# A change to a kernel

A Trainium2 kernel in Tile. Each change is traced through the code before it is run; then its result is given, and at the end why.

## The inputs

From the reference program:

~~~python
D_MODEL = 1024
BATCH = 1
SEQ = 512
DEPTH = 1
GRID_W = 64
CTX_LEN = 256
EPS = 1e-6
MLA_HEADS = 4
MLA_Q_LORA = 256
MLA_KV_LORA = 128
MLA_NOPE = 128
MLA_ROPE = 64
MLA_V = 128
MLA_WIDTH = MLA_HEADS * MLA_V
ROPE_BASE = 10000.0
ATTN_BLOCK = 128
HG_HEADS = 4
HG_K = 128
HG_V = 64
HG_WIDTH = HG_HEADS * HG_V
HG_CHUNK = 64
FN_GROUPS = 4
FN_GROUP_DIM = 64
FN_WIDTH = FN_GROUPS * FN_GROUP_DIM
MIX_WIDTH = MLA_WIDTH + HG_WIDTH + FN_WIDTH
FFN_HIDDEN = -(-8 * D_MODEL // (3 * 256)) * 256
O_CQ = 0
O_CKV = O_CQ + MLA_Q_LORA
O_KR = O_CKV + MLA_KV_LORA
O_HQ = O_KR + MLA_ROPE
O_HFF = O_HQ + HG_HEADS * HG_K
O_HFB = O_HFF + HG_HEADS * HG_K
O_HI = O_HFB + HG_HEADS * HG_K
O_HG = O_HI + HG_WIDTH
O_FN = O_HG + HG_WIDTH
IN_WIDTH = O_FN + FN_WIDTH
DEPTH_2 = 2
D_FF = 4 * D_MODEL
NORM_EPS = 1e-6
N_EVEN = (DEPTH_2 + 1) // 2
N_ODD = DEPTH_2 // 2
GDN_HEADS = 8
GDN_HEAD_DIM = 64
GDN_WIDTH = GDN_HEADS * GDN_HEAD_DIM
GDN_CONV = 4
GDN_CHUNK = 64
SC_CONV = 3
NSA_HEADS = 16
def setup_inputs(seed=0):
    out = dict(first_inputs(seed))
    for name, value in second_inputs(seed + 1).items():
        if name != "x":
            out[name + "_2"] = value
    return out
def setup_inputs(seed=0):
    import zlib
    import numpy as np
    out = dict(_drawn_inputs(seed))
    spreads = {}
    factors = {'norm1_g': 4.46,
     'q_norm_g': 8.0,
     'kv_norm_g': 8.0,
     'hg_norm_g': 7.572,
     'mix_norm_2': 38.477,
     'mlp_norm_2': 200.0,
     'final_norm_2': 190.141,
     'ev_o_norm_2': 200.0,
     'od_cmp_pos_2': 200.0,
     'norm2_g': 8.0,
     'od_cmp_k_w1_2': 23.272,
     'od_cmp_k_w2_2': 23.176,
     'od_w_in_2': 8.0,
     'od_cmp_v_w1_2': 8.0,
     'od_cmp_v_w2_2': 8.0,
     'od_w_out_2': 8.0}
    for name, (base, spread) in spreads.items():
        noise = np.random.default_rng([zlib.crc32(name.encode()), seed]).standard_normal(out[name].shape)
        drawn = base * np.exp(spread * noise) if base else spread * noise
        out[name] = jnp.asarray(drawn.astype(out[name].dtype))
    for name, factor in factors.items():
        out[name] = (out[name] * factor).astype(out[name].dtype)
    return out
~~~

## The kernel

This version passes the check below. Parts that the changes do not touch are left out, as marked.

~~~python
# ... lines 1 to 5 stand in the diff
from concourse import mybir
F32 = mybir.dt.float32
F32R = mybir.dt.float32r
U32 = mybir.dt.uint32
I32 = mybir.dt.int32
AF = mybir.ActivationFunctionType
OP = mybir.AluOpType
AX = mybir.AxisListType
PSUM = bass.MemoryType.PSUM
D = 1024
T = 512
# ... lines 17 to 42 left out
NCST = _cst_cols()
NCST2 = _cst2_cols()
TAB = ["mcos", "msin"]
class Body:
    def __init__(self, tc, I, O, dbg=None, stop=None):
        self.tc, self.nc, self.I, self.O = tc, tc.nc, I, O
        self.dbg = dbg or {}
        self.stop = stop
        self.side, self.ticks, self.done = [], 1, set()
    def pool(self, name, bufs, **k):
        return self.es.enter_context(self.tc.tile_pool(name=name, bufs=bufs, reuse_waits="tile", **k))
    def tags(self, **k):
        for n, bufs in k.items():
            self.pools[n] = self.pool(n, bufs)
    def psum(self, **k):
        for n, bufs in k.items():
            self.pools[n] = self.pool(n, bufs, space=PSUM)
    def t(self, tag, shape, dtype=F32, name=None):
        return self.pools[tag].tile(list(shape), dtype, name=name or tag, tag=tag)
    def sm(self, shape, dtype=F32, name="sm"):
        return self.psm_.tile(shape, dtype, name=name, tag="sm")
    def bank(self, shape=(128, 512), name="bk", tag="b"):
        return self.pools[tag].tile(list(shape), F32, name=name, tag=tag)
    def bank2(self, shape=(128, 1024), name="bb"):
        return self.pools["bb"].tile(list(shape), F32, name=name, tag="bb")
    def debug(self, name, ap, dst=None):
        if name in self.dbg:
            d = self.O[name] if dst is None else dst(self.O[name])
            self.nc.sync.dma_start(d, ap)
    def split(self, hi, lo, src):
        self.nc.scalar.copy(hi, src)
        self.nc.vector.tensor_tensor(lo, src, hi.bitcast(F32), OP.subtract)
    def wload(self, name, idx, kt, w, eng=None):
        nc = self.nc
        n = kt * w
        self.tick()
        raw = self.praw.tile([128, n], F32, name="raw", tag="raw")
        nc.sync.dma_start(raw, self.I[name][idx])
        hi = self.phi.tile([128, n], F32R, name="whi", tag="whi")
        lo = self.plo.tile([128, n], F32R, name="wlo", tag="wlo")
        nc.scalar.copy(hi, raw)
        (eng or nc.vector).tensor_tensor(lo, raw, hi.bitcast(F32), OP.subtract)
        return hi.rearrange("p (k w) -> p k w", k=kt), lo.rearrange("p (k w) -> p k w", k=kt)
    def tick(self):
        for _ in range(self.ticks):
            if self.side:
                self.side.pop(0)()
# ... lines 90 to 94 left out
    def fmg(self, out, W, c0, cn, h, cols=slice(None)):
        wh, wl = W
        kt = wh.shape[1]
        for k in range(kt):
            self.mm3(out, wh[:, k, c0:c0 + cn], wl[:, k, c0:c0 + cn], h[0](k)[:, cols], h[1](k)[:, cols],
                     k == 0, k == kt - 1)
            yield
    def fm(self, *a, **k):
# ... lines 103 to 109 stand in the diff
            try:
                d = next(e[1])
                e[0] = d if isinstance(d, str) else n + d
            except StopIteration:
                self.lights.remove(e)
        def force():
            light(next(e for e in self.lights if due(e, True)))
        with self.tc.manual_schedule(engines={mybir.EngineType.PE}):
            for need in heavy:
                n += 1
                for e in list(self.lights):
                    if due(e):
                        light(e)
                while need and need not in self.done:
# ... lines 124 to 135 stand in the diff
        nc = self.nc
        nc.vector.tensor_scalar(v, ss, 1.0 / n, 1e-6, op0=OP.mult, op1=OP.add)
        nc.vector.tensor_scalar(r.bitcast(I32), v.bitcast(I32), -0.5, float(0x5f3759df), op0=OP.mult, op1=OP.add)
        for _ in range(3):
            nc.vector.tensor_tensor(a, r, r, OP.mult)
# ... lines 141 to 143 left out
    def rsq_sm(self, ss, n, w):
        t = self.prs.tile([128, 3, 8], F32, name="rs", tag="rs")
        return self.rsq(ss, n, *[t[:, i, :w] for i in range(3)])
    def by_token(self, out, sq, n=1, sel=None):
        w = sq(0).shape[1] // 128
        sel = self.ones[:, 0:1] if sel is None else sel
# ... lines 150 to 154 left out
    def spread(self, out, r, D, lhs=None):
        w = r.shape[1]
        lhs = self.ones if lhs is None else lhs
        self.nc.vector.tensor_tensor(D.rearrange("p (t i) -> p t i", t=w), self.ident[:, None, :].to_broadcast([128, w, 128]),
                                     r[:, :, None].to_broadcast([128, w, 128]), OP.mult)
# ... lines 160 to 162 left out
    def vcol(self, n, i=None):
        v, (o, w) = (self.vec, VEC[n]) if n in VEC else (self.vec2, VEC2[n])
        return v[:, o:o + w] if i is None else v[:, o + i:o + i + 1]
    def phase(self):
        st = ExitStack()
        self.es = st
        return st
    def run(self):
        with ExitStack() as es:
            self.es = es
            self.pools = {}
            self.pc = self.pool("cst", 1)
# ... lines 175 to 177 left out
            self.psm_ = self.pool("sm", 12)
            self.prs = self.pool("rs", 2)
            self.tags(s=12, w=5)
            for ph in (self.block1, self.ffn1, self.gdn, self.mlp0, self.nsa, self.mlp1):
                if ph == self.ffn1:
                    self.pn = self.pool("pn", 1)
                    cst2 = self.pn.tile([128, NCST2], F32, name="cst2")
                    self.nc.sync.dma_start(cst2, self.I["cst2"])
                    self.vec2 = self.pn.tile([128, NV2], F32, name="vec2")
# ... lines 187 to 192 stand in the diff
                    return
    def block1(self):
        self.tags(hp0=3, hp1=3, hw0=4, hw1=4, st0=3, st1=3, fc=2, V=2, o=4)
        self.p1 = self.pool("p1", 1)
        outer = self.es
        with self.phase():
            self.psum(b=2, hb0=1, hb1=1, bb=2)
            self.block1_in(self.start())
        with self.phase():
            self.psum(b=2, bb=3)
# ... lines 203 to 205 left out
    def mod_piece(self, pm, g, k, half):
        nc = self.nc
        raw = self.praw.tile([128, 1024], F32, name="raw", tag="raw")
        c = g * 2048 + half * 1024
        nc.sync.dma_start(raw, self.I["w_mod"][k * 128:(k + 1) * 128, c:c + 1024])
        for j in range(2):
            q = 32 * (2 * half + j)
            nc.tensor.matmul(pm[q:q + 32, :], self.cs[:, k, :], raw[:, j * 512:(j + 1) * 512], start=k == 0, stop=k == 7)
    def mod_turn(self, pm, g):
        nc = self.nc
        sm = self.t("w", [128, 512], name="mods")
        nc.vector.tensor_copy(sm, pm)
        pt = self.bank((128, 4, 128), name="pmt")
# ... lines 219 to 225 left out
    def start(self):
        nc, I = self.nc, self.I
        self.vec = self.pc.tile([128, NV], F32, name="vec")
        nc.sync.dma_start(self.vec, I["vec"])
        xt, ct = [self.t("s", [128, 4, 512]) for _ in range(2)], self.t("s", [128, 8, 256])
# ... lines 231 to 234 left out
        self.cs = self.p1.tile([128, 8, 32], F32, name="cs")
# ... lines 236 to 240 left out
        self.ident = c("ident")
# ... lines 242 to 277 left out
        G = self.p1.tile([128, 8, 2], F32, name="G1")
# ... lines 279 to 297 left out
    def block1_in(self, modulate_ctx):
# ... lines 299 to 302 left out
        def gates(d, blk):
            F, FC = self.t("s", [128, 4, 4, 128], name="F"), self.t("fc", [128, 2, 4, 128])
            for m in range(4):
                W = self.wload("w_in", blk + m, 8, 128)
# ... lines 307 to 312 left out
        def project(blk, h, evac):
            W = self.wload("w_in", blk, 8, 128)
            z = self.bank(name="z")
            self.fm(z, W, 0, 128, h)
            evac(z)
# ... lines 318 to 322 left out
        def token_major(blk, n, evac):
            W = [self.wload("w_tm", blk + i, 4, 256) for i in range(2)]
            for t in range(n):
                z = self.bank(name="zt")[:, :256]
                for i in range(2):
                    self.tm(z, W[i], self.hx if t < 4 else self.hc, slice((t % 4) * 128, (t % 4) * 128 + 128),
                            k0=4 * i, last=i == 1)
                evac(t, z)
        def latent():
            t = self.t("s", [128, 2, 768], name="ckv")
            self.ckv, self.kr = t[:, 0], t[:, 1]
            for m, dst in ((0, self.ckv), (1, self.kr)):
                W = self.wload("w_in", 12 + m, 8, 128)
# ... lines 336 to 367 left out
    def hg_levels(self, d, KB, QA, F, n, score):
# ... lines 369 to 372 left out
        for l in range(7):
# ... lines 374 to 377 left out
            nb = n * 64 // m
# ... lines 379 to 394 left out
        pt = self.bank((128, 4, 128), name="kbt", tag=f"hb{d}")
        for h in range(4):
            nc.tensor.transpose(pt[:, h], KBc[:, h], self.ident)
        kt = self.t(f"hw{d}", [128, 4, 128], name="kt")
# ... lines 399 to 415 left out
        S = None
        for c in ((0, 1), (1, 0))[d]:
            S = self.hg_advance(d, KC[:, c], self.V(4 + c), Tt[:, c], S)
        F, Q = flat(F4), flat(self.Q)
# ... lines 420 to 487 left out
        cat = self.t("s", [128, 2, 2, 512], F32R, name="cat")
# ... lines 489 to 525 left out
        W = self.wload("w_fourier", 0, 2, 256)
        cat = self.t("s", [128, 2, 2, 512], F32R, name="cat")
# ... lines 528 to 539 left out
    def mla_prepare(self):
# ... lines 541 to 547 left out
        ss = self.bank2(name="ss")
# ... lines 549 to 562 left out
        KS = self.t("s", [128, 2, 768], F32R, name="KS")
        KS = [KS[:, 0], KS[:, 1]]
        self.split(KS[0], KS[1], self.kr)
        q = [lambda k: qn[:, 0, k], lambda k: qn[:, 1, k]]
        W = self.wload("w_uqr", 0, 2, 256)
        QS = self.t("s", [128, 4, 512], F32R, name="QS")
# ... lines 569 to 579 left out
        self.kvn, self.qn, self.KS, self.QS = kvn, q, KS, QS
    def mla(self):
        nc = self.nc
        kvn, q, KS, QS = self.kvn, self.qn, self.KS, self.QS
        W = self.wload("w_ukv", 0, 1, 1024)
# ... lines 585 to 592 left out
        def head(h):
            K = self.t("s", [128, 2, 768], F32R, name="KN")
# ... lines 595 to 601 left out
            QN = QNs[-1][:, h % 2]
# ... lines 603 to 607 left out
        for h in range(4):
            if h % 2 == 0:
                cat = self.t("s", [128, 2, 2, 512], F32R, name="cat")
                self.cat_at.append([cat[:, 0], cat[:, 1]])
            K, QN = nxt
# ... lines 613 to 615 left out
    def mla_head(self, h, K, KS, QN, QS, mV, ohi, olo):
        nc = self.nc
        scale = 1.0 / math.sqrt(192.0)
        for qt in range(4):
            t = slice(qt * 128, qt * 128 + 128)
            S = self.bank2(name="S")
# ... lines 622 to 628 left out
            P = self.t("hp0", [128, 768], name="P")
# ... lines 630 to 632 left out
            pt = S.rearrange("p (j t) -> p j t", j=8)
            for j in range(6):
                nc.tensor.transpose(pt[:, j], P[:, j * 128:(j + 1) * 128], self.ident)
            PT = self.t("hp1", [128, 6, 128], name="PTs")
# ... lines 637 to 641 left out
    def block1_out(self):
        nc = self.nc
        self.cat = [lambda k, i=i: (self.cat_at[k // 2][i] if k < 4 else (self.cat_hg, self.cat_fn)[k // 2 - 2][i])[:, k % 2]
                    for i in range(2)]
# ... lines 646 to 650 left out
        for m in range(8):
            W = self.wload("w_out", m, 8, 128)
# ... lines 653 to 657 left out
        ps = self.bank2(name="ss")[:, :512]
# ... lines 659 to 661 left out
        G = self.pc.tile([128, 8], F32, name="G2")
# ... lines 663 to 681 left out
    def mlp(self, groups, hidden, down, evac):
# ... lines 683 to 687 left out
        def go_down(c, hid):
            for q in range(4):
                W = self.wload(*down(c, q), 256)
# ... lines 691 to 702 left out
    def prenorm(self, k, acc):
# ... lines 704 to 706 left out
        nc.vector.scalar_tensor_tensor(self.h[1](k), x, g, self.h[0](k).bitcast(F32), op0=OP.mult, op1=OP.subtract)
        for a, s in acc:
            self.sumsq(a, x, k, 1.0 if s is None else s[:, k:k + 1])
    def nt(self, name):
        return self.pn.tile([128, 512], F32, name=name, tag=name)
    @property
    def rB(self):
        for _ in self.rB_steps():
            pass
        return self._rB
    def rB_steps(self):
        if callable(self._rB):
# ... lines 719 to 725 stand in the diff
            self.done.add("rB")
        self._rB = f
    def spread_sb(self, ps, r, name):
        self.spread(ps, r, self.nt("rv"))
        t = self.nt(name)
        self.nc.scalar.copy(t, ps)
        return t
    def ffn1(self):
        nc = self.nc
        self.psum(b=2, c=4, ss=2)
        acc = [self.nt("acc"), self.nt("rv")]
        g = self.pc.tile([128, 8], F32, name="G3")
        nc.vector.tensor_tensor(g, self.vcol("fng"), self.vcol("mixn")[:, :8], OP.mult)
        groups = [[20, 21]] + [list(range(i, i + 4)) for i in range(0, 20, 4)]
        def hidden(j, hi, lo):
            z = [self.bank(name="gu", tag="c") for _ in range(2)]
            if j == groups[0][0]:
                W = [self.wload("w_gu", 2 * j + i, 8, 128) for i in range(2)]
# ... lines 744 to 746 left out
            else:
                for i in range(2):
                    self.fm(z[i], self.wload("w_gu", 2 * j + i, 8, 128), 0, 128, self.h)
# ... lines 750 to 761 left out
        def f():
            ps = self.bank(name="ss", tag="g")
            s0, s1 = self.by_token(ps, lambda k: acc[0]), self.by_token(ps[:, 4:], lambda k: acc[1])
            r = self.rsq_sm(s0, D, 4)
            v = self.sm([128, 4])
            nc.vector.tensor_tensor(v, r, r, OP.mult)
            nc.vector.tensor_tensor(v, v, s1, OP.mult)
            rB = self.rsq_sm(v, D, 4)
            nc.vector.tensor_tensor(rB, rB, r, OP.mult)
            yield 8
            self._rB = self.spread_sb(ps, rB, "rB")
            self.done.add("rB")
            yield "f2"
            ps = self.bank(name="rs", tag="g")
            self.spread(ps, r, self.t("w", [128, 512], name="rv"))
            rx = self.nt("acc")
            nc.scalar.copy(rx, ps)
            for k in range(8):
                nc.vector.scalar_tensor_tensor(self.x(k), self.x(k), self.vcol("fng", k), rx, op0=OP.mult, op1=OP.mult)
        self._rB = f
    def gdn(self):
        nc = self.nc
        self.tags(cv=2, p=8, t2=5, l=5, S=1)
        self.psum(b=2, g=3, sc=2, lv=1)
        self.pv = self.pool("vv", 1)
        self.wq, self.half, self.ke, self.cb, self.cat = [], [], [], [], []
        def heavy():
            yield from self.front_first()
            for n in "z0 z1 f1 z2 f2 z3 f3 s0 s1 s2 s3".split():
                yield from {"f": self.front, "z": self.silu_z, "s": self.short_conv}[n[0]](int(n[1]))
            self.done.add("h")
            yield "r0"
            self.cats = [lambda k, i=i: (self.cb[i] if k < 4 else self.cat[i])[:, k % 4] for i in range(2)]
            yield from self.mix_part("ev_out", self.cats)
# ... lines 796 to 812 left out
    def mix_part(self, w, c):
        for m in range(8):
            z = self.bank(name="z")
            yield from self.fmg(z, self.wload(w, m, 6, 128), 0, 128, c)
            self.nc.vector.tensor_tensor(self.x(m), self.x(m), z, OP.add)
    def mix_out(self, w, c, layer, n=1):
        nc = self.nc
        acc = self.nt("acc")
        for m in range(8):
            if m % n == 0:
                W = self.wload(*w(m))
            z = self.bank(name="z")
            self.fm(z, W, m % n * 128, 128, c)
            nc.vector.tensor_tensor(self.x(m), self.x(m), z, OP.add)
            self.debug(f"x2m_{layer}", self.x(m), lambda o: o[:, m])
            if m == 0:
                self.gains(self.vcol("mlpn")[:, 8 * layer:8 * layer + 8])
            self.prenorm(m, [(acc, None)])
        self.norm_of(acc)
    def sv(self, n, name):
        return self.pv.tile([128, n], F32, name=name, tag=name)
    def narrow(self, name, w, out, tag="b"):
        nc = self.nc
        raw = self.praw.tile([128, 8, w], F32, name="raw", tag="raw")
        nc.sync.dma_start(raw, self.I[name][0].rearrange("p (k w) -> p k w", k=8))
        W = self.phi.tile([128, 8, 2, w], F32R, name="whi", tag="whi")
        self.split(W[:, :, 0], W[:, :, 1], raw)
        z = self.bank(name="zn", tag=tag)[:2 * w]
        for k in range(8):
            for i in range(2):
                nc.tensor.matmul(z, W[:, k].rearrange("p i w -> p (i w)"), self.h[i](k), start=k + i == 0, stop=k + i == 8)
            yield 1
        yield "rB"
        t = self.t("w", [128, 512], name="nw")[:2 * w]
        nc.vector.tensor_tensor(t, z, self.rB[:2 * w], OP.mult)
        yield 2
        pt = self.bank((128, 4, 128), name="nt", tag=tag)
        for k in range(4):
            nc.tensor.transpose(pt[:, k, :2 * w], t[:, k * 128:(k + 1) * 128], self.ident[:2 * w, :2 * w])
        c = out.shape[2]
        nc.scalar.copy(out, pt[:, :, :c])
        nc.vector.tensor_tensor(out, out, pt[:, :, w:w + c], OP.add)
# ... lines 855 to 868 left out
        nc.scalar.activation(e, e, AF.Exp, scale=-1.0)
# ... lines 870 to 912 left out
    def spawn(self, g):
        self.lights.append([0, g])
# ... lines 915 to 960 left out
        def turn(src, n="tr"):
            pt = self.bank(name=n, tag="g")
            for t in range(4):
                c = slice(t * 128, t * 128 + 128)
                nc.tensor.transpose(pt[:, c], src[:, c], self.ident)
            return pt
        ss = self.sv(16, f"ss{p % 2}").rearrange("p (i c) -> p i c", i=2)
# ... lines 968 to 985 left out
        kb, qs, qg = [self.t("t2", [128, 512], name=n) for n in ("kb", "qs", "qg")]
# ... lines 987 to 995 left out
        pt = turn(qg)
# ... lines 997 to 1028 left out
        MC, Y, X, V = L
# ... lines 1030 to 1056 left out
        ps = self.bank((128, 16, 32), name="lv", tag="lv")
# ... lines 1058 to 1066 left out
        ps = self.bank((128, 16, 32), name="lv", tag="lv")
# ... lines 1068 to 1080 left out
    def scan(self, hf):
# ... lines 1082 to 1087 left out
        kn, U, Y, A = tok(KN), tok(VB), MT.rearrange("p b (a t i) -> p b a t i", a=2, t=4),             AT.rearrange("p b (a t i) -> p b a t i", a=2, t=4)
# ... lines 1089 to 1115 left out
        O = tok(MT)
        S = self.t("S", [128, 2, 2, 64])
        nc.gpsimd.memset(S, 0.0)
        for c in range(8):
# ... lines 1120 to 1127 left out
            if c < 7:
                su = self.bank((128, 2, 64), name="su", tag="sc")
# ... lines 1130 to 1158 left out
    def readout(self, hf):
        nc = self.nc
        O = self.half[hf][2]
        ss = self.sv(16, f"os{hf}")
# ... lines 1163 to 1171 left out
        for pr in range(2):
# ... lines 1173 to 1175 left out
            pt = self.bank(name="oT", tag="g")
# ... lines 1177 to 1205 left out
    def mlp2(self, layer, finish):
        nc = self.nc
        def hidden(j, hi, lo):
            W = self.wload("w_up", 32 * layer + j, 8, 128)
# ... lines 1210 to 1221 left out
    def mlp0(self):
        self.psum(b=2, c=5)
        acc = []
        def finish(m):
            self.debug("x2_1", self.x(m), lambda o: o[:, m])
            if m == 0:
                acc.append(self.nt("acc"))
                self.gains(self.vcol("mixn")[:, 8:])
            self.prenorm(m, [(acc[0], None)])
        self.mlp2(0, finish)
        self.norm_of(acc[0])
    def mlp1(self):
        nc = self.nc
        self.psum(b=2, c=5)
        self.tags(out=2)
        acc = []
        def finish(m):
            x = self.x(m)
            if m == 0:
                acc.append(self.nt("acc"))
            self.sumsq(acc[0], x, m)
            nc.scalar.activation(x, x, AF.Copy, scale=self.vcol("fn2", m))
        self.mlp2(1, finish)
        ss = self.bank((128, 4), name="ss")
        r = self.rsq_sm(self.by_token(ss, lambda k: acc[0]), D, 4)
        for t in range(4):
            o = self.t("out", [128, 1024])
            for i in range(2):
                pt = self.bank((128, 4, 128), name="xt", tag="c")
                for k in range(4):
                    nc.tensor.transpose(pt[:, k], self.x(4 * i + k)[:, t * 128:(t + 1) * 128], self.ident)
                d = o[:, 512 * i:512 * i + 512]
                src = pt.rearrange("p k c -> p (k c)")
                if i:
                    nc.scalar.activation(d, src, AF.Copy, scale=r[:, t:t + 1])
                else:
                    nc.vector.tensor_scalar(d, src, r[:, t:t + 1], None, op0=OP.mult)
# ... lines 1259 to 1266 stand in the diff
        self.c3 = lambda n: c3[:, CST3[n][0]:CST3[n][0] + CST3[n][1]]
# ... lines 1268 to 1364 stand in the diff
    def nsa_rope(self, x):
        nc = self.nc
        y, t = [self.t("w", [128, 512], name=n) for n in ("ry", "rt")]
        nc.vector.stream_shuffle(y, x, [i ^ 8 if i < 16 else i for i in range(32)])
        nc.gpsimd.tensor_tensor(t, x, self.tab[:, 0], OP.mult)
        nc.gpsimd.tensor_tensor(y, y, self.tab[:, 1], OP.mult)
        nc.vector.tensor_tensor(t, t, y, OP.add)
        return t
    def nsa_query(self, x):
        nc = self.nc
        t = self.nsa_rope(x)
        Q = []
        for a in range(2):
            q = self.t("qs", [128, 512], F32R, name="QS")
            r, o = slice(64 * a, 64 * a + 64), slice(64 - 64 * a, 128 - 64 * a)
            nc.scalar.copy(q[r], t[r])
            nc.vector.tensor_tensor(q[o], t[r], q[r].bitcast(F32), OP.subtract)
            Q.append(q)
# ... lines 1383 to 1400 stand in the diff
                w1 = self.praw.tile([128, 4, 256], F32, name="w1", tag="raw")
                nc.sync.dma_start(w1, self.I["w_c1"][4 * i + q].rearrange("p (k c) -> p k c", k=4))
                for k in range(4):
                    j = 4 * q + k
                    x = self.t("w", [128, 4, 31], name="blk")
# ... lines 1406 to 1496 stand in the diff
        W = W[:, order]
    K, N = W.shape
    out = []
    for k0 in range(0, K, kt * 128):
        for n0 in range(0, N, w):
            out.append(W[k0:k0 + kt * 128, n0:n0 + w].reshape(kt, 128, w).transpose(1, 0, 2).reshape(128, kt * w))
    return np.ascontiguousarray(np.stack(out))
def _constants(np):
    c, c2 = np.zeros((128, NCST), np.float32), np.zeros((128, NCST2), np.float32)
    def put(n, a):
        d, (o, w) = (c, CST[n]) if n in CST else (c2, CST2[n])
        d[:, o:o + w] = a.reshape(128, -1)
    p = np.arange(128)
    put("ident", np.eye(128))
# ... lines 1511 to 1516 left out
        same = s // (2 * b) == t // (2 * b)
# ... lines 1518 to 1532 left out
    rows, col = np.repeat(np.arange(8), 64), np.tile(np.arange(64), 8)
# ... lines 1534 to 1552 left out
    nrope = np.zeros((128, 2, 512), np.float32)
# ... lines 1554 to 1559 left out
def arrays(inp):
    import numpy as np
    g = lambda n: np.asarray(inp[n])
    fm = lambda a: np.asarray(a).reshape(-1, 128).T
    A = dict(_constants(np))
# ... lines 1565 to 1596 left out
    A["w_tm"] = np.concatenate([_blocks(np, w[:, n:n + 256], kt=4) for n in (HI, FN)])
    A["w_fourier"] = _blocks(np, g("w_fourier")[0], kt=2)
    uq = np.arange(768).reshape(4, 192)
    A["w_uqn"] = _blocks(np, g("w_uq")[0], list(uq[:, :128].ravel()), kt=2, w=512)
    A["w_uqr"] = _blocks(np, g("w_uq")[0], list(uq[:, 128:].ravel()), kt=2, w=256)
    ukv = np.arange(1024).reshape(4, 256)
    A["w_ukv"] = _blocks(np, g("w_ukv")[0], list(ukv[:, :128].ravel()) + list(ukv[:, 128:].ravel()), kt=1, w=1024)
    A["w_out"] = _blocks(np, g("w_out")[0], w=128)
    gu = np.arange(2 * FF1).reshape(2, -1, 128).transpose(1, 0, 2).ravel()
    A["w_gu"] = _blocks(np, g("w_gate_up")[0], gu, w=128)
    A["w_down"] = _blocks(np, g("w_down")[0][:2560], kt=4)
    A["w_down_t"] = _blocks(np, g("w_down")[0][2560:], kt=2)
# ... lines 1609 to 1611 left out
    A["w_ev"] = _blocks(np, w, order, w=128)
    A["w_ab"] = _blocks(np, np.concatenate([w[:, 2048:2064], np.zeros((D, 16), np.float32)], 1), w=32)
    A["w_up"] = np.concatenate([_blocks(np, a, w=128) for a in g("w_up_2")])
    A["w_down_2"] = np.concatenate([_blocks(np, a, kt=4) for a in g("w_down_2")])
    w2 = g("od_w_in_2")[0]
    n = lambda i: r(1024 + 256 * i, 256)
    A["w_od"] = _blocks(np, w2, r(0, 1024) + n(0) + n(1) + n(2) + n(4), w=128)
    A["w_nv"] = np.concatenate([_blocks(np, w2, n(i), kt=4) for i in (3, 5)])
    A["w_gl"] = _blocks(np, np.concatenate([w2[:, 2560:], np.zeros((D, 16), np.float32)], 1), w=64)
# ... lines 1621 to 1627 stand in the diff
    return {k: np.ascontiguousarray(a) for k, a in A.items()}
def kernel(**inputs):
    import concourse.bacc as bacc
    from concourse.bass_utils import run_bass_kernel_spmd
    A = arrays(inputs)
    nc = bacc.Bacc("TRN2", target_bir_lowering=False, num_devices=1)
    I = {k: nc.dram_tensor("in_" + k, a.shape, mybir.dt.from_np(a.dtype), kind="ExternalInput").ap() for k, a in A.items()}
    O = {"o": nc.dram_tensor("out_o", (T, D), F32, kind="ExternalOutput").ap()}
    with tile.TileContext(nc, schedule_with_timeline_sim=True) as tc:
        Body(tc, I, O).run()
    r = run_bass_kernel_spmd(nc, [{"in_" + k: a for k, a in A.items()}], core_ids=[0])
    return r.results[0]["out_o"].reshape(1, T, D)
~~~

## The check

Each version is built for the chip and then run in the instruction-level simulator with its race detector on. The run must end, and the outputs must be finite and agree with the reference within bounds. A version can fail by a data race, a semaphore race, a deadlock, NaN or inf, wrong values, a read of memory that it has not written, or a refusal by the build. The simulator fills memory that was never written with NaN and refuses most reads of bytes that still belong to an earlier tile. Tile gives a tile its slot at its first write; tiles of one tag take their slots in the order in which the code first writes them, while other ready work may be reordered; a deadlock over slots is found when the kernel is built. The race detector takes semaphore waits and drains, with what follows from them, as order. Queue order serves between TensorE's matmuls and transposes, except in the row-tile case below; on another engine it does not order a compute instruction's write after an earlier compute instruction's read, whatever the distance. It also counts as data races, when nothing orders them, two engines on one PSUM bank and 32-partition quadrant, reads included; two matmuls from different row tiles of one tiling mode into one bank and quadrant; and two Pool instructions in which different Q7 cores both read or both write the same 16 partitions, the cores being counted from each operand's start partition. A wait on an engine's compute instruction covers its earlier compute instructions. Most reads of SBUF or PSUM bytes last written under another tensor's name are refused, padding included.

## Change 1, to the kernel above

~~~diff
--- before.py
+++ after.py
@@ -1,5 +1,4 @@
 import math
-DELAY, NP, NPT, NQ = 2, 4, 4, 5
 from contextlib import ExitStack
 import concourse.bass as bass
 import concourse.tile as tile
@@ -103,7 +102,7 @@
         for _ in self.fmg(*a, **k):
             pass
     def weave(self, heavy, lights):
-        n, self.lights = 0, [[0, g] for g in lights]
+        n, self.lights, self.done = 0, [[0, g] for g in lights], set()
         def due(e, force=False):
             return e[0] in self.done if isinstance(e[0], str) else force or e[0] <= n
         def light(e):
@@ -124,12 +123,17 @@
                     force()
             while self.lights:
                 force()
-    def tm(self, out, W, h, rows, cols=slice(None), k0=0, last=True):
+    def tm(self, *a, **k):
+        for _ in self.tmg(*a, **k):
+            pass
+    def tmg(self, out, W, h, rows, cols=slice(None), k0=0, last=True):
         wh, wl = W
         kt = wh.shape[1]
         for k in range(kt):
             self.mm3(out, h[0](k0 + k)[:, rows], h[1](k0 + k)[:, rows], wh[:, k, cols], wl[:, k, cols],
                      k0 + k == 0, last and k == kt - 1)
+            if k % 2:
+                yield
     def parts(self, hi, lo, n):
         return [lambda k: hi[k // n][:, k % n], lambda k: lo[k // n][:, k % n]]
     def rsq(self, ss, n, v, r, a):
@@ -187,6 +191,7 @@
                     self.nc.sync.dma_start(self.vec2, self.I["vec2"])
                     self.c = lambda n: cst2[:, CST2[n][0]:CST2[n][0] + CST2[n][1]]
                 with self.phase():
+                    self.pools.pop("pt", None)
                     ph()
                 self.es = es
                 if self.stop == ph.__name__:
@@ -719,7 +724,7 @@
             yield from self._rB()
     def norm_of(self, acc):
         def f():
-            ps = self.bank(name="ss")
+            ps = self.bank(name="ss", tag="pt" if "pt" in self.pools else "b")
             self.rt = self.rsq(self.by_token(ps, lambda k: acc), D, *[self.pn.tile([128, 4], F32, name=n, tag=n) for n in ("r4v", "r4", "r4a")])
             yield 5
             self._rB = self.spread_sb(ps, self.rt, "rB")
@@ -1259,8 +1264,8 @@
             nc.sync.dma_start(self.O["o"][t * 128:(t + 1) * 128, :], o)
     def nsa(self):
         nc = self.nc
-        self.tags(cat=3, P=NP, PT=NPT, q=2, qs=NQ, pc=1)
-        self.psum(S=5, b=2, o=1)
+        self.tags(cat=2, P=4, PT=3, q=2, qs=5, pc=2, o=2, ev=2)
+        self.psum(S=3, b=2, pt=2, ov=1)
         self.pv = self.pool("vv", 1)
         c3 = self.sv(384, "cst3")
         nc.sync.dma_start(c3, self.I["cst3"])
@@ -1268,97 +1273,163 @@
         self.mI = self.pv.tile([128, 2, 128], F32R, name="mI")
         nc.scalar.copy(self.mI[:, 0], self.ident)
         nc.scalar.copy(self.mI[:, 1], self.c3("causal"))
-        tab = self.t("s", [128, 2, 512], name="tab")
-        nc.sync.dma_start(tab, self.I["nrope"])
-        self.tab = tab
-        X = [self.t("s", [128, 4, 512], name="X2") for _ in range(2)]
-        for i in range(2):
-            for m in range(2):
-                t = self.nsa_proj(8 + 2 * i + m, None, "w", "S")
+        self.tab = self.t("s", [128, 2, 512], name="tab")
+        nc.sync.dma_start(self.tab, self.I["nrope"])
+        self.X = [self.t("s", [128, 4, 512], name="X2") for _ in range(2)]
+        self.VA = self.t("s", [128, 2, 4, 256], name="VA")
+        self.KS, self.X1, self.Q1, self.PcT, self.RG, self.cat = [], {}, {}, {}, {}, []
+        def project(p):
+            self.X1[p] = yield from self.nsa_proj(p, None, "q")
+            self.done.add(f"x{p}")
+            self.Q1[p] = self.nsa_query(self.X1[p])
+            self.done.add(f"q{p}")
+        def heavy():
+            yield from self.nsa_first()
+            self.r8 = self.nt("rv")
+            nc.vector.tensor_scalar(self.r8, self.rB, 0.125, None, op0=OP.mult)
+            yield from project(0)
+            yield from self.nsa_v(0)
+            yield from self.nsa_v(1)
+            yield from project(1)
+            for i in range(2):
+                yield from self.nsa_k(0, i)
+            for p in range(2, 6):
+                yield from project(p)
+            yield "cmp"
+            for i in range(2):
+                yield from self.nsa_k(1, i)
+            for p in range(6, 8):
+                yield from project(p)
+            self.done.add("h")
+            yield "cat5"
+            yield from self.mix_part("od_out", [lambda k, i=i: self.cat[k][:, i] for i in range(2)])
+        self.weave(heavy(), [self.nsa_gates(), self.compress(self.X), self.nsa_units()] + [self.nsa_blocks(g) for g in range(4)])
+        for k in range(8):
+            self.debug("nsa", self.cat[k][:, 0].bitcast(F32), lambda o: o[:, k])
+        self.mix_out(lambda m: ("od_out2", m // 2, 2, 256), [lambda k, i=i: self.cat[6 + k][:, i] for i in range(2)], 1, 2)
+    def nsa_first(self):
+        nc = self.nc
+        z = [self.bank(name="z", tag=t) for t in "bbSS"]
+        for i in range(4):
+            yield from self.fmg(z[i], self.wload("w_od", 8 + i, 8, 128), 0, 128, self.h)
+            if i == 0:
+                self.spawn(self.rB_steps())
+                continue
+            yield "rB"
+            for j in [0, 1] if i == 1 else [i]:
+                t = self.t("w", [128, 512], name="np")
+                nc.vector.tensor_tensor(t, z[j], self.rB, OP.mult)
                 for a in range(2):
-                    r, g = slice(64 * a, 64 * a + 64), 2 * m + a
-                    (nc.vector.tensor_copy if a else nc.scalar.copy)(X[i][:64, g], t[r])
-                    (nc.scalar.copy if a else nc.vector.tensor_copy)(X[i][64:, g, :511], t[r, 1:])
-        self.nsa_gates()
-        self.r8 = self.nt("rv")
-        nc.vector.tensor_scalar(self.r8, self.rB, 0.125, None, op0=OP.mult)
-        VA = self.VA = self.t("s", [128, 2, 4, 256], name="VA")
-        self.KS = []
-        def values(i):
-            W = [self.wload("w_nv", 2 * i + j, 4, 256) for j in range(2)]
-            for t in range(4):
-                z = self.bank(name="zv")[:, :256]
-                for j in range(2):
-                    self.tm(z, W[j], self.h, slice(t * 128, t * 128 + 128), k0=4 * j, last=j == 1)
-                nc.vector.tensor_scalar(VA[:, i, t], z, self.rt[:, t:t + 1], None, op0=OP.mult)
-        def keys(half, i):
-            if i == 0:
-                self.KS += [self.t("s", [128, 2, 2, 512], F32R, name="KS") for _ in range(2)]
-            t = self.nsa_rope(self.nsa_proj(12 + 2 * i + half, self.r8, "w"))
-            for a in range(2):
-                K = self.KS[2 * half + a]
-                r, o = slice(64 * a, 64 * a + 64), slice(64 - 64 * a, 128 - 64 * a)
-                hi, lo = K[:, 0, i], K[:, 1, i]
-                nc.scalar.copy(hi[r], t[r])
-                nc.scalar.copy(hi[o], t[r])
-                nc.vector.tensor_tensor(lo[r], t[r], hi[r].bitcast(F32), OP.subtract)
-                nc.vector.tensor_copy(lo[o], lo[r].bitcast(F32))
-        X1, Q1 = {}, {}
-        def project(p):
-            X1[p] = self.nsa_proj(p, None, "q", eng=nc.gpsimd)
-        def turn(p):
-            Q1[p] = self.nsa_query(X1[p])
-        pc = {}
-        def scores(g):
-            pc[g] = self.nsa_compressed(g, [X1[2 * g], X1[2 * g + 1]])
-        work = [[(project, 0), (turn, 0)], [(project, 1), (turn, 1)], [(values, 0)], [(keys, 0, 0)],
-                [(scores, 0), (keys, 0, 1)], [(values, 1)], [(keys, 1, 0)], [(keys, 1, 1)]]
-        for _ in self.compress(X):
-            for f, *a in work.pop(0):
-                f(*a)
-        PcT = {0: self.nsa_turned(pc[0])}
-        self.cat, O = [], {}
-        def first(g, j):
-            O[g, j] = self.bank(name="o", tag="o")
-            for a in range(2):
-                i = 2 * j + a
-                nc.tensor.matmul(O[g, j][64 * a:64 * a + 64], self.VC[32 * i:32 * i + 32, g], PcT[g][32 * i:32 * i + 32],
-                                 start=True, stop=False)
-        def last(g, j):
-            cat = self.t("cat" if g < 3 else "s", [128, 2, 2, 512], F32R, name="cat") if j == 0 else self.cats
-            self.cats = cat
-            self.cat.append(cat[:, j])
-            self.split(cat[:, j, 0], cat[:, j, 1], O.pop((g, j)))
-        def turned(g):
-            PcT[g] = self.nsa_turned(pc[g])
+                    X, r, g = self.X[j // 2], slice(64 * a, 64 * a + 64), 2 * (j % 2) + a
+                    (nc.vector.tensor_copy if a else nc.scalar.copy)(X[:64, g], t[r])
+                    (nc.scalar.copy if a else nc.vector.tensor_copy)(X[64:, g, :511], t[r, 1:])
+        self.done.add("X")
+    def nsa_v(self, i):
+        W = [self.wload("w_nv", 2 * i + j, 4, 256) for j in range(2)]
+        for t in range(4):
+            z = self.bank(name="zv")[:, :256]
+            for j in range(2):
+                yield from self.tmg(z, W[j], self.h, slice(t * 128, t * 128 + 128), k0=4 * j, last=j == 1)
+            self.nc.vector.tensor_scalar(self.VA[:, i, t], z, self.rt[:, t:t + 1], None, op0=OP.mult)
+    def nsa_k(self, half, i):
+        nc = self.nc
+        if i == 0:
+            self.KS += [self.t("s", [128, 2, 2, 512], F32R, name="KS") for _ in range(2)]
+        t = self.nsa_rope((yield from self.nsa_proj(12 + 2 * i + half, self.r8, "w")))
+        for a in range(2):
+            K = self.KS[2 * half + a]
+            r, o = slice(64 * a, 64 * a + 64), slice(64 - 64 * a, 128 - 64 * a)
+            hi, lo = K[:, 0, i], K[:, 1, i]
+            nc.scalar.copy(hi[r], t[r])
+            nc.scalar.copy(hi[o], t[r])
+            nc.vector.tensor_tensor(lo[r], t[r], hi[r].bitcast(F32), OP.subtract)
+            nc.vector.tensor_copy(lo[o], lo[r].bitcast(F32))
+        self.done.add(f"k{half}{i}")
+    def nsa_blocks(self, g):
+        for n in (f"x{2 * g + 1}", "cmp0", "gates"):
+            yield n
+        P = yield from self.nsa_compressed(g, [self.X1[2 * g], self.X1[2 * g + 1]])
+        yield 10
+        self.PcT[g] = self.nsa_turned(P)
+        self.done.add(f"b{g}")
+    def nsa_units(self):
+        nc = self.nc
         units = [(g, j, qt, a, u) for g in range(4) for j in range(2) for qt in range(4) for a in range(2)
                  for u in ([(0, 1)] if qt < 2 else [(0,), (1,)])]
-        ahead = {(0, 1): [(project, 0)], (0, 3): [(project, 1)], (1, 1): [(scores, None)], (1, 2): [(turn, 0)],
-                 (1, 3): [(turned, None), (turn, 1)]}
-        late = []
-        def finish():
-            (g, j, qt, a, u), st = late.pop(0)
-            if (qt, a) == (0, 0):
-                first(g, j)
-            self.nsa_values(g, a, qt, u, st, O[g, j])
-            if (qt, a, u) == (3, 1, (1,)):
-                last(g, j)
-        for n, (g, j, qt, a, u) in enumerate(units):
-            late.append((units[n], self.nsa_unit(g, 4 * g + 2 * j + a, qt, u, Q1[2 * g + j][a])))
-            if len(late) > DELAY:
-                finish()
-            if g < 3 and a == 1 and u[-1] == 1:
-                for f, k in ahead.get((j, qt), []):
-                    f(g + 1 if k is None else 2 * g + 2 + k)
-        while late:
-            finish()
-        for k in range(8):
-            self.debug("nsa", self.cat[k][:, 0].bitcast(F32), lambda o: o[:, k])
-        self.mix_out(lambda m: ("od_out", m, 8, 128), [lambda k, i=i: self.cat[k][:, i] for i in range(2)], 1)
+        P, PT, todo = {}, {}, []
+        def scores(n):
+            g, j, qt, a, u = units[n]
+            if (qt, a, u[0]) == (0, 0, 0):
+                self.su = self.sv(16, f"su{j}").rearrange("p (t a i) -> p t a i", t=4, a=2)
+            P[n] = self.nsa_unit(g, qt, u, self.Q1[2 * g + j][a], self.su[:, qt, a])
+            if (a, u[-1]) == (1, 1):
+                h = 4 * g + 2 * j
+                nc.vector.reciprocal(self.su[:, qt], self.su[:, qt])
+                nc.vector.tensor_tensor(self.RG[g][:, qt, 2 * j:2 * j + 2, 1:], self.su[:, qt], self.G[:, qt, h:h + 2, 1:], OP.mult)
+        def turn(n):
+            _, _, qt, a, u = units[n]
+            pt = self.bank((128, 4, 128), name="pt", tag="pt")
+            PT[n] = self.t("PT", [128, 4, 128])
+            p, m = P.pop(n), qt + 1
+            for x in range(len(u)):
+                for k in range(m):
+                    nc.tensor.transpose(pt[:, x * m + k], p[:, x, k * 128:(k + 1) * 128], self.ident)
+            nb = len(u) * m
+            (nc.vector.tensor_copy if n % 2 else nc.scalar.copy)(PT[n][:, :nb], pt[:, :nb])
+        def values(n):
+            g, j, qt, a, u = units[n]
+            if (a, u[0]) == (0, 0):
+                self.ov = self.bank((128, 2, 3, 64), name="ov", tag="ov")
+                r = slice(64 * j, 64 * j + 64)
+                nc.tensor.matmul(self.ov[:, :, 0], self.PcT[g][r, qt * 128:qt * 128 + 128], self.VC[r, g], start=True, stop=True)
+            o, p = self.ov, PT.pop(n)
+            for x, i in enumerate(u):
+                for k in range(qt + 1):
+                    nc.tensor.matmul(o[:, a, 1 + i], p[:, x * (qt + 1) + k], self.VA[:, i, k, g * 64:g * 64 + 64], start=k == 0, stop=k == qt)
+            if (a, u[-1]) == (1, 1):
+                if qt == 0:
+                    self.to = self.t("o", [128, 4, 2, 64], name="to")
+                to, t = self.to, self.t("ev", [128, 2, 3, 64])
+                nc.vector.tensor_tensor(t, o, self.RG[g][:, qt, 2 * j:2 * j + 2, :, None].to_broadcast([128, 2, 3, 64]), OP.mult)
+                nc.gpsimd.tensor_tensor(to[:, qt], t[:, :, 0], t[:, :, 1], OP.add)
+                nc.gpsimd.tensor_tensor(to[:, qt], to[:, qt], t[:, :, 2], OP.add)
+                if qt == 3:
+                    todo.append((n + 4, g, j, to))
+        def out(g, j, to):
+            if j == 0:
+                self.ct = self.t("cat" if g < 2 else "s", [128, 2, 2, 512], F32R, name="cat")
+            pt = self.bank((128, 4, 128), name="pt", tag="pt")
+            for t in range(4):
+                nc.tensor.transpose(pt[:, t], to[:, t].rearrange("p a d -> p (a d)"), self.ident)
+            c = self.ct[:, j]
+            self.cat.append(c)
+            self.split(c[:, 0], c[:, 1], pt.rearrange("p t q -> p (t q)"))
+            self.done.add(f"cat{2 * g + j}")
+        def ready(n):
+            if n < len(units):
+                g, j = units[n][:2]
+                for x in (f"k{g // 2}1", f"q{2 * g + j}", f"b{g}"):
+                    if x not in self.done:
+                        yield x
+                scores(n)
+        for n in range(3):
+            yield from ready(n)
+            yield 1
+        for n in range(len(units) + 1):
+            if n < len(units):
+                turn(n)
+            if n:
+                values(n - 1)
+            yield from ready(n + 3)
+            while todo and (todo[0][0] <= n or n == len(units)):
+                if todo[0][1] == 2 and "h" not in self.done:
+                    yield "h"
+                out(*todo.pop(0)[1:])
+            yield 1
     def nsa_proj(self, blk, r, tag, bank="b", eng=None):
         W = self.wload("w_od", blk, 8, 128, eng)
         z = self.bank(name="z", tag=bank)
-        self.fm(z, W, 0, 128, self.h)
+        yield from self.fmg(z, W, 0, 128, self.h)
         t = self.t(tag, [128, 512], name="np")
         self.nc.vector.tensor_tensor(t, z, self.rB if r is None else r, OP.mult)
         return t
@@ -1383,18 +1454,21 @@
         return Q
     def nsa_gates(self):
         nc = self.nc
+        yield 10
         G = self.sv(192, "G").rearrange("p (t c) -> p t c", t=4)
-        for _ in self.narrow("w_gl", 64, G):
-            pass
+        yield from self.narrow("w_gl", 64, G, "pt")
         nc.scalar.activation(G, G, AF.Sigmoid)
         self.G = G.rearrange("p t (h b) -> p t h b", b=3)
+        self.done.add("gates")
     def compress(self, X):
         nc = self.nc
+        yield "X"
         w2 = self.t("pc", [128, 384], name="w2")
         nc.sync.dma_start(w2, self.I["w_c2"])
         w2k, w2v = w2[:, :256].rearrange("p (k c) -> p k c", k=2), w2[:, 256:].rearrange("p (k c) -> p k c", k=2)
         self.KC = self.sv(128, "KC").rearrange("p (g n) -> p g n", g=4)
-        self.VC = self.sv(256, "VC").rearrange("p (g d) -> p g d", g=4)
+        self.VC = self.sv(512, "VC").rearrange("p (g a d) -> p g a d", g=4, a=2)
+        nc.gpsimd.memset(self.VC, 0.0)
         for i in range(2):
             pm = [self.bank((128, 4, 31), name="hid", tag="S") for _ in range(2)]
             for q in range(4):
@@ -1406,91 +1480,74 @@
                     nc.vector.tensor_scalar(x, X[i][:, :, 2 * j:2 * j + 481:16], self.vcol("cpos", j), None, op0=OP.add)
                     for m in range(2):
                         nc.tensor.matmul(pm[m], w1[:, k, m * 128:m * 128 + 128], x, start=j == 0, stop=j == 15)
-                yield
+                    yield 1
             H = self.t("w", [128, 2, 4, 32], name="hid")
             nc.gpsimd.memset(H, 0.0)
             for m in range(2):
                 nc.scalar.activation(H[:, m, :, :31], pm[m], AF.Silu)
-            ps = self.bank((128, 4, 128), name="c2")
+            yield 3
+            ps = self.bank((128, 4, 128), name="c2", tag="pt")
             if i == 0:
                 for m in range(2):
                     nc.tensor.matmul(ps[:, 0], w2k[:, m], H[:, m].rearrange("p g n -> p (g n)"), start=m == 0, stop=m == 1)
                 nc.scalar.activation(self.KC, ps[:, 0].rearrange("p (g n) -> p g n", g=4), AF.Copy, scale=0.125)
+                self.done.add("cmp0")
             else:
                 for j in range(4):
                     for g in range(4):
                         for m in range(2):
                             nc.tensor.matmul(ps[32 * j:32 * j + 32, g, :64], H[:, m, g], w2v[:, m], start=m == 0, stop=m == 1)
-                nc.scalar.copy(self.VC, ps[:, :, :64])
+                for j in range(4):
+                    r = slice(32 * j, 32 * j + 32)
+                    nc.scalar.copy(self.VC[r, :, j % 2], ps[r, :, :64])
+        self.done.add("cmp")
     def nsa_compressed(self, g, cur):
         nc = self.nc
         P = self.t("w", [128, 4, 4, 32], name="Pc")
         mask = lambda n, h: self.c3(n).rearrange("p (t n) -> p t n", t=4)[:, :, None, :].to_broadcast([128, 4, h, 32])
         for a in range(2):
             r = slice(64 * a, 64 * a + 64)
-            ps = self.bank((128, 4, 2, 32), name="cs")
+            ps = self.bank((128, 4, 2, 32), name="cs", tag="pt")
             for j in range(2):
                 for t in range(4):
                     nc.tensor.matmul(ps[:, t, j], cur[j][r, t * 128:(t + 1) * 128], self.KC[r, g], start=True, stop=True)
             nc.vector.tensor_tensor(P.rearrange("p t (j a) n -> p t j a n", a=2)[:, :, :, a], ps, mask("cmask", 2), OP.min)
+            yield 1
         m = self.sv(64, "cm").rearrange("p (i c) -> p i c", i=4)
+        RG = self.RG[g] = self.sv(48, f"RG{g % 2}").rearrange("p (t h b) -> p t h b", t=4, h=4)
         P3 = P.rearrange("p t h n -> p (t h) n")
-        b = lambda a: a[:, :, None].to_broadcast([128, 16, 32])
         nc.vector.tensor_reduce(m[:, 0], P3, axis=AX.X, op=OP.max, negate=True)
-        nc.vector.tensor_tensor(P3, P3, b(m[:, 0]), OP.add)
+        nc.vector.tensor_tensor(P3, P3, m[:, 0, :, None].to_broadcast([128, 16, 32]), OP.add)
         nc.scalar.activation(P3, P3, AF.Exp)
         nc.vector.tensor_tensor(P, P, mask("cvalid", 4), OP.mult)
         nc.vector.reduce_sum(m[:, 1], P3, AX.X)
         nc.vector.tensor_scalar(m[:, 1], m[:, 1], 1e-30, None, op0=OP.max)
         nc.vector.reciprocal(m[:, 2], m[:, 1])
-        t4 = lambda a: a.rearrange("p (t h) -> p t h", t=4)
-        nc.vector.tensor_tensor(t4(m[:, 3]), t4(m[:, 2]), self.G[:, :, 4 * g:4 * g + 4, 0], OP.mult)
-        nc.vector.tensor_tensor(P3, P3, b(m[:, 3]), OP.mult)
+        nc.vector.tensor_tensor(RG[:, :, :, 0], m[:, 2].rearrange("p (t h) -> p t h", t=4), self.G[:, :, 4 * g:4 * g + 4, 0], OP.mult)
         return P
     def nsa_turned(self, P):
         nc = self.nc
-        pt = self.bank((128, 4, 128), name="ct")
+        pt = self.bank((128, 4, 128), name="ct", tag="pt")
         for t in range(4):
             nc.tensor.transpose(pt[:, t], P[:, t].rearrange("p h n -> p (h n)"), self.ident)
         T = self.t("pc", [128, 512], name="PcT")
         nc.scalar.copy(T, pt.rearrange("p t q -> p (t q)"))
         return T
-    def nsa_unit(self, g, h, qt, u, Q):
+    def nsa_unit(self, g, qt, u, Q, su):
         nc = self.nc
         n, w = 128 * (qt + 1), len(u)
         t = slice(128 * qt, n)
-        m = self.sm([128, 4, 2], name="nm")
+        m = self.sm([128, 2], name="nm")
         S = self.bank((128, w, 512 // w), name="S", tag="S")
         for x, i in enumerate(u):
             for j in range(2):
                 nc.tensor.matmul(S[:, x, :n], Q[:, t], self.KS[g][:, j, i, :n], start=j == 0, stop=False)
             nc.tensor.matmul(S[:, x, t], self.mI[:, 0], self.mI[:, 1], start=False, stop=True)
-        us = slice(u[0], u[-1] + 1)
-        nc.vector.tensor_reduce(m[:, 0, us], S[:, :, :n], axis=AX.X, op=OP.max, negate=True)
+        nc.vector.tensor_reduce(m[:, :w], S[:, :, :n], axis=AX.X, op=OP.max, negate=True)
         P = self.t("P", [128, w, 512 // w])
         for x, i in enumerate(u):
-            nc.scalar.activation(P[:, x, :n], S[:, x, :n], AF.Exp, bias=m[:, 0, i:i + 1], accum_out=m[:, 1, i:i + 1])
-        nc.vector.reciprocal(m[:, 2, us], m[:, 1, us])
-        nc.vector.tensor_tensor(m[:, 3, us], m[:, 2, us], self.G[:, qt, h, 1:3][:, us], OP.mult)
-        for x, i in enumerate(u):
-            if i == 0:
-                nc.vector.tensor_scalar(P[:, x, :n], P[:, x, :n], m[:, 3, i:i + 1], None, op0=OP.mult)
-            else:
-                nc.gpsimd.tensor_tensor(P[:, x, :n], P[:, x, :n], m[:, 3, i:i + 1].to_broadcast([128, n]), OP.mult)
+            nc.scalar.activation(P[:, x, :n], S[:, x, :n], AF.Exp, bias=m[:, x:x + 1], accum_out=su[:, i:i + 1])
         return P
-    def nsa_values(self, g, a, qt, u, P, o):
-        nc = self.nc
-        pt = self.bank((128, 4, 128), name="pt")
-        PT = self.t("PT", [128, 4, 128])
-        blocks = [(x, i, k) for x, i in enumerate(u) for k in range(qt + 1)]
-        for y, (x, i, k) in enumerate(blocks):
-            nc.tensor.transpose(pt[:, y], P[:, x, k * 128:(k + 1) * 128], self.ident)
-        nb = len(blocks)
-        (nc.vector.tensor_copy if qt == 2 else nc.scalar.copy)(PT[:, :nb], pt[:, :nb])
-        r, t = slice(64 * a, 64 * a + 64), slice(128 * qt, 128 * qt + 128)
-        for y, (x, i, k) in enumerate(blocks):
-            nc.tensor.matmul(o[r, t], self.VA[:, i, k, g * 64:g * 64 + 64], PT[:, y], start=False,
-                             stop=qt == 3 and i == 1 and k == 3)
 def _blocks(np, W, order=None, kt=8, w=256):
     W = np.asarray(W)
     if order is not None:
@@ -1621,7 +1678,9 @@
     A["w_c1"] = np.concatenate([_blocks(np, g(f"od_cmp_{c}_w1_2")[0], kt=4) for c in "kv"])
     k2, v2 = (g(f"od_cmp_{c}_w2_2")[0] for c in "kv")
     A["w_c2"] = np.concatenate([_blocks(np, np.concatenate([k2, k2], 1), kt=2, w=128)[0], _blocks(np, v2, kt=2, w=64)[0]], 1)
-    A["od_out"] = _blocks(np, g("od_w_out_2")[0], w=128)
+    w = g("od_w_out_2")[0]
+    A["od_out"] = _blocks(np, w[:768], kt=6, w=128)
+    A["od_out2"] = _blocks(np, w[768:], kt=2)
     w = g("ev_w_out_2")[0]
     A["ev_out"] = _blocks(np, np.concatenate([w[512:], w[:256]]), kt=6, w=128)
     A["ev_out2"] = _blocks(np, w[256:512], kt=2)
~~~

### Trace

1. Hunks in order.
- `DELAY, NP, NPT, NQ` removed.
- `weave` resets `self.done`.
- `tm` wraps generator `tmg`, yielding on odd k.
- `run` pops `"pt"` before each phase.
- `norm_of` takes its bank from `pt` when that tag exists.
- `nsa` pools: cat 3→2, PT 4→3, pc 1→2, new o=2, ev=2; PSUM S=3, b=2, pt=2, ov=1.
- `nsa` body becomes `heavy` plus seven lights; new `nsa_first`, `nsa_v`, `nsa_k`, `nsa_blocks`, `nsa_units` (tiles `su{j}`, `RG`, `ov`, `to`, `ev`).
- `nsa_proj` and `nsa_gates` become generators; gates use bank `pt`.
- `compress`: VC widened to [128,4,2,64] and memset; `c2` moves to `pt`.
- `nsa_compressed`: `cs` in `pt`, gate goes to `RG`; `ct` in `pt`.
- `nsa_unit` sums into `su`; `nsa_values` removed.
- `od_out` split into 768 and 256 rows.

2. Space. PSUM: 3+2+2+1 = 8 banks; `ov` is 2·3·64·4 = 1536 B, one bank. SBUF per partition: cat −8 KiB, PT −2, pc +2, o +4, ev +3072 B, VC +1 KiB, su/RG under 1 KiB. Growth is small. The removed constants had their only printed use in the old `tags` line.

3. The `done` reset. Do stale names matter? `"h"` from `gdn` and `"rB"` would pass early without it; now they are cleared. `narrow` yields `"rB"` and `rB_steps`, spawned at i == 0, adds it. In `mix_out` of `nsa`, `norm_of` only stores `f`; it runs in `mlp1` after the pop, so it falls to tag `b`, which exists there.

4. `nsa_first` slots. z = b,b,S,S. z0 and z1 are read after `yield "rB"` at i=1; the `ss` bank sits in `pt` next to `zn` from the gates: two tiles, two slots. `zn` is read after `"rB"`, and `ss` does not need its slot. `nt` follows later. No cycle arises.

5. S tag. `compress` starts on `"X"`, after z2, z3 were read. `pm` takes two of three slots. Unit scores wait on `k01`, `q0`, `b0`. `b0` needs `cmp0` only, so scores can begin while i=1 holds two `pm` slots; one S slot remains, and each S is freed by its own Exp, which does not depend on `pm`. This serialises and does not lock.

6. Counting heavy ticks. `nsa_first`: 32 plus 3 string yields = 35, `"X"` set on the way to tick 36. project(0): ticks 36–43. `nsa_v`: 4 t × 2 j × 2 yields = 16 each, ticks 44–75. project(1): 76–83, `x1` set before tick 84. `nsa_k(0,0)` 84–91, `nsa_k(0,1)` 92–99, `k01` set before tick 100. project(2..5): 100–131.
`compress` starts at tick 36: i=0 gives 16 yields (36–51), H at 52, `yield 3`, `cmp0` at 55; i=1 runs 55–70, H at 71, VC copies and `"cmp"` at 74. So is `self.VC` traced before `values(0)` reads it? Yes, 74 < 100.

7. pc tag, 2 slots. w2 is last read at tick 74. `nsa_blocks(0)`: x1 at 84, cmp0 85, gates 86, two `yield 1`, chain at 88, `yield 10`, PcT0 near 98. Blocks 1 waits on `x3`, set before tick 116; PcT1 near 130 takes w2's slot. Blocks 2 waits on `x5`, set before tick 132; PcT2 near 146 needs PcT0's slot, whose readers are `values` of g=0.

8. Pace of units. Per (g,j): 2+2+4+4 = 12 units; 96 in all. The light steps once per tick: ready(0..2) from about tick 100, loop n=0 near 103. Loop n runs ready(n+3). q1 is ready. ready(24) is at n=21, tick about 124, and needs `b1` (about 130). values of g=0 end at n=24, about tick 133. PcT2 at 146 comes after; the slot is free in trace order.

9. RG tags, pool `pv` with one buffer: `RG{g % 2}`. RG2 shares with RG0. RG2's first write follows `x5` (132) +cmp0, gates, two halves: tick about 136. Last RG0 read is `values(23)` at n=24. `b1`: x3 seen at 116, 117, 118 first half, 119 second, 120 chain with `yield 10`, 130 turned. Units are ahead of blocks in the list, so they resume at 131 (n=21), then n=22 at 132, n=23 at 133, n=24 at 134. The RG2 write at 136 is later by two ticks. RG3 against RG1: `x7` comes after `yield "cmp"` (132), k1 133–148, project 6, 7 149–164, set before 165; RG3 near 169. values(47) at n=48; ready(48) at n=45 (tick 155) needs `k11` (149), `q4`, `b2` (146): present. n=48 at 158 < 169. In order.

10. q tag, 2 slots. X1[2] is written before tick 108 and needs X1[0]'s slot, read by `nsa_compressed(0)` at 86–87: traced. X1[4] (124) needs X1[2], read at 118–119. X1[6] (157) needs X1[4], read at 134–135. Closed.

11. qs tag, 5 slots, 2 tiles per query. Q0a, Q0b, Q1a, Q1b, Q2a fill five. Q2b, written before tick 108, needs Q0a's slot. Q0a (a=0) is read by scores of units 0, 2, 4, 5, 8, 9. scores(0..2) at ticks 100–102 (one more tick may pass for the chained string waits), scores(3) at 103, scores(9) at about 109–110. So Q2b's write by `nc.scalar.copy(q[r], t[r])` is traced before scores(8), (9) that read the slot's holder. Can Tile resolve this? PE order is fixed by `manual_schedule(engines={PE})`; scalar and vector may be reordered, so the copy may wait. PE needs Q2b only at scores(24). The next `qs` tiles queue behind it in order: Q3a needs Q0b (scores 11, tick 111), traced at 116. Q3b needs Q1a (scores 21, tick 121), Q4a (124) needs Q1b (scores 23, 123), Q4b needs Q2a (scores 33, about 140), Q5a (132) needs Q2b (scores 35), Q5b needs Q3a (scores 45).

12. The delayed queries hold `w` tiles. `t` from `nsa_rope` stays live until both halves are written; w has 5 slots. Query 4's `t` (124) is held until scores(33); query 5's `t` (132) until scores(45), tick about 152. Meanwhile `Pc` of g=2 (134) is held to 146. `nsa_k(1,0)` at 141 allocates np, ry, rt: with t4 (scores 33 at n=30, tick 140, traced), t5, Pc2 held, three more fit in 5 once t4 frees. `nsa_k(1,1)` at 149: t5 held, Pc2 free, earlier rt free once KS is written. Fits. The np evacuation frees bank b for PE, and has a slot each time.

13. s tag, 12 slots: tab, X×2, VA, KS×4, cat×2 plus x and h tiles whose allocation lines are left out. `out` for g=2 waits on `"h"`; the count cannot be formed.

14. `su{j}`, one buffer: su0 of the next g is written after the multiply into RG; scores order closes it. `reciprocal` reads su[:,qt], both a and both i written by then.

15. `ov` accumulation. The first matmul writes `ov[:, :, 0]` with start and stop, K=64 rows `r`, moving VC[r,g] of 128 columns. Each branch group runs start..stop without another start between; the Trainium skill, PSUM — Partial Sum Buffer, says a start clears bits, not data, so finished columns stay. Row tiles: the compressed matmul uses 64 rows, the others 128, a different tiling mode. j=0 and j=1 use separate tiles, separated by the vector read.

16. Values. PcT rows are (h n), h = 2j+a; rows 64j..64j+32 are a=0. VC[32j', :, j'%2] places row block j' into column a = j'%2, zeros elsewhere: block-diagonal, correct. RG index 2j+a matches G head 4g+2j+a. `to` transposed gives rows (a d), as before. Pool adds read SBUF, all from partition 0. `od_out`: 8 blocks kt=6; `od_out2`: 4 blocks of 2×256, index m//2, column m%2·128.

17. `cs` tiles: a=0 and a=1 are row tiles 0 and 64 on `pt`; bank reuse waits on the vector read.

18. No certain fault appears. The riskiest places are slot waits on `qs` and `w` against the fixed PE order (steps 11–12), closed by tick counts with slim margins, and RG2 two ticks after `values(23)`. The forecast is a pass, with a build deadlock as the main risk.

Verdict before the run: it passes the check (chance of passing: 62 in 100).

### Result

The version passed the check.

## Why change 1 passed

A near version failed with a data race:

~~~text
PsumBankConflict: PSUM bank conflict (core 0): PE WRITE(ov_13863) and the earlier PE WRITE(ov_13863) both use PSUM bank 7, partitions 0-31, and nothing orders them: the earlier instruction is PE instruction #9073 and engine PE is only synchronized with PE instructions through #9047. PSUM collision: two Tensor Engine matmuls from different row tiles (stationary operands at SBUF partitions 0 and 32, tiling mode 32x128) write the same PSUM bank quadrant (partitions 0-127 and 0-127) without ordering. The PE array runs different row tiles of one tiling mode concurrently; on trn2 this is NRT error 1004 (PSUM_COLLISION) at 4 or more fp32 columns per matmul and silently wrong sums at 1-2 columns.
[cut]
~~~

From that version to this one:

~~~diff
--- before.py
+++ after.py
@@ -1381,7 +1381,6 @@
             if (a, u[0]) == (0, 0):
                 self.ov = self.bank((128, 2, 3, 64), name="ov", tag="ov")
-                for i in range(2):
-                    r = slice(64 * j + 32 * i, 64 * j + 32 * i + 32)
-                    nc.tensor.matmul(self.ov[:, i, 0], self.PcT[g][r, qt * 128:qt * 128 + 128], self.VC[r, g], start=True, stop=True)
+                r = slice(64 * j, 64 * j + 64)
+                nc.tensor.matmul(self.ov[:, :, 0], self.PcT[g][r, qt * 128:qt * 128 + 128], self.VC[r, g], start=True, stop=True)
             o, p = self.ov, PT.pop(n)
             for x, i in enumerate(u):
@@ -1469,5 +1468,6 @@
         w2k, w2v = w2[:, :256].rearrange("p (k c) -> p k c", k=2), w2[:, 256:].rearrange("p (k c) -> p k c", k=2)
         self.KC = self.sv(128, "KC").rearrange("p (g n) -> p g n", g=4)
-        self.VC = self.sv(256, "VC").rearrange("p (g d) -> p g d", g=4)
+        self.VC = self.sv(512, "VC").rearrange("p (g a d) -> p g a d", g=4, a=2)
+        nc.gpsimd.memset(self.VC, 0.0)
         for i in range(2):
             pm = [self.bank((128, 4, 31), name="hid", tag="S") for _ in range(2)]
@@ -1498,5 +1498,7 @@
                         for m in range(2):
                             nc.tensor.matmul(ps[32 * j:32 * j + 32, g, :64], H[:, m, g], w2v[:, m], start=m == 0, stop=m == 1)
-                nc.scalar.copy(self.VC, ps[:, :, :64])
+                for j in range(4):
+                    r = slice(32 * j, 32 * j + 32)
+                    nc.scalar.copy(self.VC[r, :, j % 2], ps[r, :, :64])
         self.done.add("cmp")
     def nsa_compressed(self, g, cur):
~~~

The weakest place is the compressed branch in `values`, where `ov` is a single PSUM bank (`ov=1`). The check's text and the message state the rule: two matmuls from different row tiles of one tiling mode must not write one bank and quadrant unordered, and TensorE queue order does not cover them. The Trainium skill, PSUM — Partial Sum Buffer, agrees.

The near version looped over `r = slice(64 * j + 32 * i, 64 * j + 32 * i + 32)`. At j=0 the stationary `PcT` slices start at partitions 0 and 32, the pair in the message, and both write partitions 0-127 of `ov`.

This version issues one matmul with `r = slice(64 * j, 64 * j + 64)`. The heads stay apart because `VC` is block-diagonal: `nc.gpsimd.memset(self.VC, 0.0)`, then `nc.scalar.copy(self.VC[r, :, j % 2], ps[r, :, :64])`. Without the memset the off-diagonal halves would be read unwritten (not run). The value matmuls that follow use 128 rows, another tiling mode, and the next `ov` tile waits for the VectorE read.

The kernel before the change also used 32-row slices in `first`, but wrote `O[g, j][64 * a:64 * a + 64]`, so different quadrants. The pass does not show how the chip treats adjacent 64-row and 128-row matmuls on one bank.

The trace in hindsight. Steps 15 and 16 decided it, though step 18 ranked slot waits above `ov`.

False: step 2, "only printed use in the old `tags` line": `DELAY` is not in that line but in `if len(late) > DELAY:`, which the change also removes. Step 5, "`b0` needs `cmp0` only": also `x1` and `gates`; "scores can begin while i=1 holds two `pm` slots": `pm` is read at tick 71, scores start at 100. Step 8, "about tick 133": 134. Step 9, "RG3 near 169": the count stays at 165 during `yield "cat5"`, and RG3 is forced once `ready(72)` stalls on `b3`; the order holds. Step 11, "Q2b only at scores(24)": scores(25).

The pass settles the `qs`, `w` and `s` slot doubts. Step 13 rested on left-out lines; step 11 guessed the scheduler's reordering.

To carry over. When a change gathers several short-K matmuls into one PSUM tile, list each one's stationary start partition and output partitions: different row tiles of one tiling mode writing the same bank and quadrant are not ordered by the TensorE queue. Where they are merged through a block-diagonal operand, check who writes its zero blocks.
